# A change to a kernel

A Trainium2 kernel in raw Bass. Each change is traced through the code before it is run; then its result is given, and at the end why.

## The inputs

From the reference program:

~~~python
D_MODEL = 2048
BATCH = 1
SEQ = 256
DEPTH = 2
N_A_LAYERS = max(1, DEPTH // 2)
N_B_LAYERS = DEPTH - N_A_LAYERS
D_SGU = D_MODEL
SGU_CHUNK = 128
SGU_GROUPS = 16
SGU_GROUP_DIM = D_SGU // SGU_GROUPS
HEAD_DIM = 128
N_HEADS = D_MODEL // HEAD_DIM
MOBA_BLOCK = 256
MOBA_TOPK = 3
Q_CHUNK = 8
D_FF = -(-8 * D_MODEL // (3 * 256)) * 256
EPS = 1e-6
kernel_name = "yoco_sgu_moba_hybrid"
_drawn_inputs = setup_inputs
def setup_inputs(seed: int = 0) -> dict:
    key = jax.random.key(seed)
    ks = iter(jax.random.split(key, 32))
    f32 = jnp.float32
    nrm = lambda shape, scale: jax.random.normal(next(ks), shape, f32) * scale
    gain = lambda shape: 1.0 + 0.02 * jax.random.normal(next(ks), shape, f32)
    return {
        "x": jax.random.normal(next(ks), (BATCH, SEQ, D_MODEL), f32),
        "a_norm": gain((N_A_LAYERS, D_MODEL)),
        "a_w_in": nrm((N_A_LAYERS, D_MODEL, 2 * D_SGU), D_MODEL ** -0.5),
        "a_ln_g": gain((N_A_LAYERS, D_SGU)),
        "a_ln_b": nrm((N_A_LAYERS, D_SGU), 0.02),
        "a_w_s": nrm((N_A_LAYERS, SGU_GROUPS, SGU_CHUNK, SGU_CHUNK), SGU_CHUNK ** -0.5),
        "a_b_s": gain((N_A_LAYERS, SGU_GROUPS, SGU_CHUNK)),
        "a_w_out": nrm((N_A_LAYERS, D_SGU, D_MODEL), D_SGU ** -0.5),
        "kv_norm": gain((D_MODEL,)),
        "w_k": nrm((D_MODEL, D_MODEL), D_MODEL ** -0.5),
        "w_v": nrm((D_MODEL, D_MODEL), D_MODEL ** -0.5),
        "k_norm": gain((HEAD_DIM,)),
        "b_norm": gain((N_B_LAYERS, D_MODEL)),
        "b_w_q": nrm((N_B_LAYERS, D_MODEL, D_MODEL), D_MODEL ** -0.5),
        "b_q_norm": gain((N_B_LAYERS, HEAD_DIM)),
        "b_w_o": nrm((N_B_LAYERS, D_MODEL, D_MODEL), D_MODEL ** -0.5),
        "ffn_norm": gain((DEPTH, D_MODEL)),
        "ffn_w_gate": nrm((DEPTH, D_MODEL, D_FF), D_MODEL ** -0.5),
        "ffn_w_up": nrm((DEPTH, D_MODEL, D_FF), D_MODEL ** -0.5),
        "ffn_w_down": nrm((DEPTH, D_FF, D_MODEL), D_FF ** -0.5),
    }
def setup_inputs(seed=0):
    import zlib
    import numpy as np
    out = dict(_drawn_inputs(seed))
    spreads = {}
    factors = {'a_norm': 3.049,
     'a_ln_g': 7.11,
     'a_ln_b': 6.998,
     'a_b_s': 4.636,
     'kv_norm': 8.0,
     'k_norm': 8.0,
     'b_norm': 8.0,
     'b_q_norm': 8.0,
     'ffn_norm': 3.37}
    for name, (base, spread) in spreads.items():
        noise = np.random.default_rng([zlib.crc32(name.encode()), seed]).standard_normal(out[name].shape)
        drawn = base * np.exp(spread * noise) if base else spread * noise
        out[name] = __import__('jax').numpy.asarray(drawn.astype(out[name].dtype))
    for name, factor in factors.items():
        out[name] = (out[name] * factor).astype(out[name].dtype)
    return out
~~~

## The kernel

This version passes the check below. Parts that the changes do not touch are left out, as marked.

~~~python
from contextlib import ExitStack
import concourse.bass as bass
from concourse import mybir
F32 = mybir.dt.float32
F32R = mybir.dt.float32r
ACT = mybir.ActivationFunctionType
ALU = mybir.AluOpType
AX_X = mybir.AxisListType.X
P = 128
CH = 512
HG = 2
RAW = 4
RING = 4
EPS = 1e-6
NEG = -1e30
class Tally:
# ... lines 17 to 24 left out
    def wait(self):
        count = self.base + self.n
        self.engine.wait_ge(self.sem, count if self.i is None else self.i * self.per + count)
    def enter(self, i, per, first=0):
# ... lines 29 to 33 left out
def yoco_kernel(nc, x, a_norm, a_w_in, a_ln_g, a_ln_b, a_w_s, a_b_s, a_w_out, kv_norm, w_k, w_v, k_norm,
                b_norm, b_w_q, b_q_norm, b_w_o, ffn_norm, ffn_w_gate, ffn_w_up, ffn_w_down, out):
    _, S, D = x.shape
    F = ffn_w_gate.shape[2]
    G = a_w_s.shape[1]
    TT = S // P
    KB = D // P
    FB = F // P
    NC = D // CH
    NF = F // CH
    HPC = CH // P
# ... lines 45 to 48 left out
    hg_before, slot_before = {}, {}
    hg, slots = 0, [0] * RAW
    for name, units, kb in PHASES:
        hg_before[name], slot_before[name] = hg, list(slots)
        hg += units * kb // HG
        per_body = (1 if kb == KB else 2) * kb // (2 * HG)
        for g in range(units * kb // (2 * HG)):
# ... lines 56 to 61 stand in the diff
    w_gate_k = [ffn_w_gate[n, :, :].rearrange("(k p) n -> p k n", p=P) for n in range(2)]
    w_up_k = [ffn_w_up[n, :, :].rearrange("(k p) n -> p k n", p=P) for n in range(2)]
    w_down_k = [ffn_w_down[n, :, :].rearrange("(k p) n -> p k n", p=P) for n in range(2)]
    w_v_k = w_v.rearrange("(k p) n -> p k n", p=P)
    w_k_k = w_k.rearrange("(k p) n -> p k n", p=P)
    w_q_k = b_w_q[0, :, :].rearrange("(k p) n -> p k n", p=P)
    w_o_k = b_w_o[0, :, :].rearrange("(k p) n -> p k n", p=P)
    x_tiles = x[0, :, :].rearrange("(t p) n -> p t n", p=P)
    out_tiles = out[0, :, :].rearrange("(t p) n -> p t n", p=P)
    with ExitStack() as ctx:
# ... lines 72 to 76 left out
        w_hi = sb("w_hi", [P, RING, HG, CH], F32R)
        w_lo = sb("w_lo", [P, RING, HG, CH], F32R)
        a_hi = sb("a_hi", [P, KB, S], F32R)
        a_lo = sb("a_lo", [P, KB, S], F32R)
        res = sb("res", [P, TT, D], F32)
        stage = sb("stage", [P, TT, CH], F32)
        ident = sb("ident", [P, P], F32)
        junk_b = sb("junk_b", [P, CH], mybir.dt.bfloat16)
        gains = sb("gains", [P, 6 * KB], F32)
# ... lines 86 to 97 left out
        A_NORM, KV_NORM, B_NORM, FFN0, FFN1, B_S = (n * KB for n in range(6))
        with ExitStack() as part:
# ... lines 100 to 102 left out
            ln_gain = sb("ln_gain", [P, D], F32, part)
            ln_bias = sb("ln_bias", [P, D], F32, part)
            w_sT = sb("w_sT", [P, G, P], F32, part)
            u_nat = sb("u_nat", [P, TT, CH], F32, part)
        with ExitStack() as part:
            w_s_nat = sb("w_s_nat", [P, G, P], F32, part)
            junk_a = sb("junk_a", [P, D], F32, part)
            rows = sb("rows", [6 * KB, P], F32, part)
# ... lines 111 to 113 left out
        with ExitStack() as part:
            o_hi = sb("o_hi", [P, KB, S], F32R, part)
            o_lo = sb("o_lo", [P, KB, S], F32R, part)
# ... lines 117 to 119 left out
            kT = sb("kT", [P, HPC, S], F32, part)
            qT = sb("qT", [P, HPC, S], F32, part)
            sq_nat = sb("sq_nat", [P, TT, HPC, P], F32, part)
            mask = sb("mask", [P, 3, P], F32, part)
            score = sb("score", [P, 3, P], F32, part)
            prob = sb("prob", [P, 3, P], F32, part)
# ... lines 126 to 131 stand in the diff
        w_used = sem("w_used")
        staged = sem("staged")
        transposed = sem("transposed")
        lhs_hi = sem("lhs_hi")
        lhs_lo = sem("lhs_lo")
        res_saved = sem("res_saved")
        x_landed = [sem(f"x_landed{c}") for c in range(NC)]
        rows_landed, ws_landed, ln_landed = sem("rows_landed"), sem("ws_landed"), sem("ln_landed")
        hgain_landed = sem("hgain_landed")
        ident_ready, mask_ready, ws_masked = sem("ident_ready"), sem("mask_ready"), sem("ws_masked")
        rows_transposed, gains_ready = sem("rows_transposed"), sem("gains_ready")
# ... lines 143 to 152 left out
        scored, maxed, exped = sem("scored"), sem("maxed"), sem("exped")
        probT_done, probT_ready, pv_done, head_out = sem("probT_done"), sem("probT_ready"), sem("pv_done"), sem("head_out")
# ... lines 155 to 157 left out
        @block.sync
        def _(sp):
            def load(slot, src, prev_hg):
# ... lines 161 to 175 stand in the diff
                load_unit(w_in_u, i * CH, i * 8 + hg_before["u"])
            with sp.Fori(0, NC) as i:
                load_unit(w_out_k, i * CH, i * 8 + hg_before["wout"])
            def gate_up(layer):
                base = hg_before[f"gu{layer}"]
# ... lines 181 to 183 left out
            def down(layer):
                base = hg_before[f"down{layer}"]
                per = FB // 4
                for c0 in range(0, NC, 2):
                    for g in range(2 * per):
                        hg0 = base + c0 * FB // HG + 2 * g
                        back = 2 if g < 2 and c0 else 6
# ... lines 191 to 195 left out
            base = hg_before["qkv"]
            load_unit(w_v_k, 0, base, after_down=True)
            load_unit(w_k_k, 0, base + 8)
            load_unit(w_q_k, 0, base + 16)
            with sp.Fori(1, NC) as i:
# ... lines 201 to 207 stand in the diff
            for c in range(NC):
                sp.wait_ge(staged, batches["out"] + c + 1 - NC)
                sp.dma_start(out_tiles[:, :, c * CH:(c + 1) * CH], res[:, :, c * CH:(c + 1) * CH])\
                    .then_inc(stored, 16)
            sp.wait_ge(stored, 16 * NC)
        @block.gpsimd
        def _(pool):
# ... lines 215 to 220 left out
            pool.wait_ge(ws_landed, 16)
            nc.gpsimd.affine_select(out=w_s_nat[:, :, :], in_=w_s_nat[:, :, :], compare_op=ALU.is_ge, fill=0.0,
                                    base=0, pattern=[[0, G], [-1, P]], channel_multiplier=1).then_inc(ws_masked, 1)
            def inverse_root(dst, src, scale, eps, done):
                step.inc(nc.gpsimd.tensor_scalar(dst, src, scale, eps, ALU.mult, ALU.add))
                step.wait()
                nc.gpsimd.tensor_tensor(dst, dst, power[:, 0:dst.shape[1]], ALU.pow).then_inc(done, 1)
# ... lines 228 to 240 left out
            def head_norms(i):
                for n, (scale, eps) in enumerate(((1.0 / P, EPS), (1.0, EPS * P))):
                    pool.wait_ge(kq_ss, i * 2 + (n + 1))
                    src = head_ss[:, n, :, :].rearrange("p t h -> p (t h)")
                    dst = head_rs[:, n, :, :].rearrange("p t h -> p (t h)")
# ... lines 246 to 250 left out
        def _(act):
            step = Tally(act, act_step)
            slot_n = list(slot_before["v"])
            def split(m, j, slot_count=None, gain=None):
# ... lines 255 to 257 left out
                if not (isinstance(m, int) and m < RING):
                    act.wait_ge(w_used, m - (RING - 1))
                src = raw[:, raw_slot, (j % 2) * HG:(j % 2 + 1) * HG, :]
                dst = w_hi[:, j % RING, :, :]
                if gain is None:
                    nc.scalar.activation(dst, src, ACT.Copy).then_inc(hi_split, 1)
                    return
                for k in range(HG):
                    kb = HG * (j % (KB // HG)) + k
# ... lines 267 to 269 left out
            def unit(m0, counts, hooks, j0=0, n=KB // HG, gain=None):
                for j in range(n):
                    split(m0 + j, j0 + j, counts[j // 2], gain)
                    for work in hooks.get(j, ()):
                        work()
            def landed(units, i=None, per=1, n=0):
                return [((slot_n[s] + n + 1) * 16) if i is None else i * (16 * per) + (slot_n[s] + n + 1) * 16
                        for s in range(RAW)]
# ... lines 278 to 293 stand in the diff
                act.wait_ge(staged, b + 1 - NC)
                nc.scalar.activation(res[:, :, c * CH:(c + 1) * CH], stage[:, :, :], ACT.Copy)
                step.inc(nc.scalar.activation(junk_b[:, :], stage[:, 0, :], ACT.Square,
                                              accum_out=sums[:, n, 0, c:c + 1]))
# ... lines 298 to 316 stand in the diff
                for t in range(TT):
                    ins = nc.scalar.activation(v_nat[:, t, c * CH:(c + 1) * CH], acc[c % 2][t][:, :],
# ... lines 319 to 324 stand in the diff
                    ins = nc.scalar.activation(junk_a[:, :], res[:, t, :], ACT.Square,
                                               accum_out=sums[:, 0, t, 0:1])
                    if t < TT - 1:
# ... lines 328 to 335 stand in the diff
                for n, bank in enumerate((tr[0], tr[1], acc[2][0], acc[2][1])):
                    ins = nc.scalar.activation(w_sT[:, 4 * n:4 * n + 4, :].rearrange("p g s -> p (g s)"),
                                               bank[:, :], ACT.Copy)
                ins.then_inc(wsT_ready, 1)
            def read_u(c):
                act.wait_ge(w_used, hg_before["u"] + 8 * (c + 1))
                if c:
                    act.wait_ge(staged, c)
# ... lines 344 to 359 left out
            def gate_up(layer, norm, last_save, last_lhs):
                base, b0 = hg_before[f"gu{layer}"], batches[f"h{layer}"]
                def read_gate(i):
                    act.wait_ge(w_used, i * 16 + (base + 8))
# ... lines 364 to 407 left out
            def read_val(i):
                act.wait_ge(w_used, i * 24 + (base + 8))
# ... lines 410 to 414 left out
            def read_kq(i, n):
                act.wait_ge(w_used, i * 24 + (base + 16 + 8 * n))
                dst = (k_nat, q_nat)[n]
                for t in range(TT):
                    ins = nc.scalar.activation(dst[:, t, :, :].rearrange("p h d -> p (h d)"), acc[1 + n][t][:, :],
                                               ACT.Copy, scale=rstd[:, 2, t:t + 1])
                ins.then_inc(kq_raw, 1)
                act.wait_ge(kq_raw, i * 2 + (n + 1))
                if n == 0:
                    if not isinstance(i, int):
                        act.wait_ge(kq_ss, i * 2)
                else:
                    act.wait_ge(kq_ss, i * 2 + 1)
                nc.scalar.activation(sq_nat[:, :, :, :].rearrange("p t h d -> p (t h d)"),
                                     dst[:, :, :, :].rearrange("p t h d -> p (t h d)"), ACT.Square)\
                    .then_inc(kq_squared, 1)
            def take_kqT(i, n):
                act.wait_ge(kq_transposed, i * 2 + (n + 1))
                dst = (kT, qT)[n]
                for j in range(2):
                    ins = nc.scalar.activation(dst[:, 2 * j:2 * j + 2, :].rearrange("p h s -> p (h s)"),
                                               tr[j][:, :], ACT.Copy, scale=head_gain[:, n:n + 1])
                ins.then_inc(kq_ready, 1)
            def exps(i, h):
                act.wait_ge(maxed, i * HPC + (h + 1))
                for t, (a, b) in enumerate(((0, 1), (1, 3))):
                    ins = nc.scalar.activation(prob[:, a:b, :].rearrange("p n s -> p (n s)"),
                                               score[:, a:b, :].rearrange("p n s -> p (n s)"), ACT.Exp,
                                               bias=neg_max[:, t:t + 1], accum_out=row_sum[:, t:t + 1])
                ins.then_inc(exped, 1)
            def take_probT(i, h):
                act.wait_ge(probT_done, i * HPC + (h + 1))
                nc.scalar.activation(probT[:, :, :].rearrange("p n s -> p (n s)"), tr[1][:, 0:3 * P], ACT.Copy)\
                    .then_inc(probT_ready, 1)
            def o_hi_part(i):
                lhs_hi_part(i + batches["o"], o_hi, i * HPC)
# ... lines 451 to 457 left out
            def qkv_body(i, first):
                ii = None if first else i
                hooks = {} if first else attention_hooks(i - 1)
                hooks[3] = [lambda: save_chunk(2, NC - 1, batches["x2"] + NC - 1)] if first else [lambda: read_kq(i - 1, 1)]
                if first:
# ... lines 463 to 469 stand in the diff
            qkv_body(0, True)
# ... lines 471 to 490 stand in the diff
            down(1)
        @block.vector
        def _(dve):
            step = Tally(dve, dve_step)
            def split(m, j, gain=None):
                dve.wait_ge(hi_split, m + 1)
                src = raw[:, j // 2 % RAW, (j % 2) * HG:(j % 2 + 1) * HG, :]
                hi, lo = w_hi[:, j % RING, :, :].bitcast(F32), w_lo[:, j % RING, :, :]
                if gain is None:
                    nc.vector.tensor_tensor(lo, src, hi, ALU.subtract).then_inc(lo_split, 1)
                    return
                for k in range(HG):
                    kb = HG * (j % (KB // HG)) + k
                    ins = nc.vector.scalar_tensor_tensor(
                        out=lo[:, k, :], in0=src[:, k, :], scalar=gains[:, gain + kb:gain + kb + 1],
                        in1=hi[:, k, :], op0=ALU.mult, op1=ALU.subtract)
                ins.then_inc(lo_split, 1)
            def unit(m0, hooks, j0=0, n=KB // HG, gain=None):
                for j in range(n):
# ... lines 510 to 527 stand in the diff
            def add_residual(phase, n_hg, c, b, saved, in_place=False):
                dve.wait_ge(w_used, hg_before[phase] + n_hg * (c + 1))
                if not in_place:
                    dve.wait_ge(transposed, b)
                    if saved:
                        dve.wait_ge(res_saved, saved)
                for t in range(TT):
                    old = res[:, t, c * CH:(c + 1) * CH]
                    ins = nc.vector.tensor_tensor(old if in_place else stage[:, t, :], acc[c % 2][t][:, :], old,
                                                  ALU.add)
                ins.then_inc(staged, 1)
            def total_squares(n, saved):
# ... lines 540 to 547 stand in the diff
            def v_stats(c):
                dve.wait_ge(v_ready, c + 1)
                for t in range(TT):
                    step.inc(nc.vector.bn_stats(ln_stats[:, t, c, :], v_nat[:, t, c * CH:(c + 1) * CH]))
                if c == NC - 1:
                    step.wait()
                    for t in range(TT):
                        ins = nc.vector.bn_aggr(ln_mv[:, t, :], ln_stats[:, t, :, :].rearrange("p c s -> p (c s)"))
                    ins.then_inc(mv_ready, 1)
            def layer_norm(c):
                dve.wait_ge(ln_rstd_ready, 1)
                dve.wait_ge(ln_landed, 32)
# ... lines 560 to 570 left out
            def gate(c):
# ... lines 572 to 574 left out
                for t in range(TT):
                    for g in range(HPC):
                        cols = slice(g * P, (g + 1) * P)
                        col = B_S + HPC * c + g
                        ins = nc.vector.scalar_tensor_tensor(
# ... lines 580 to 587 stand in the diff
                else:
                    hooks = {5: [lambda c=c: layer_norm(c)],
                             7: [lambda c=c: gate(c - 1),
                                 lambda c=c: lhs_lo_part(batches["gated"] + c - 1, g_hi, g_lo, HPC * (c - 1))]}
                unit(hg_before["u"] + 8 * c, hooks)
# ... lines 593 to 600 left out
            def gate_up(layer, norm, first_hooks):
                base, b0 = hg_before[f"gu{layer}"], batches[f"h{layer}"]
                def hidden(i, u_end):
                    dve.wait_ge(w_used, u_end)
# ... lines 605 to 609 left out
                    ins.then_inc(staged, 1)
# ... lines 611 to 641 left out
            def square_sums(i, n):
                dve.wait_ge(kq_squared, i * 2 + (n + 1))
                nc.vector.tensor_reduce(head_ss[:, n, :, :], sq_nat[:, :, :, :], AX_X, ALU.add).then_inc(kq_ss, 1)
            def norm_heads(i, n):
                dve.wait_ge(kq_rs, i * 2 + (n + 1))
                nat = (k_nat, q_nat)[n][:, :, :, :].rearrange("p t h d -> p (t h) d")
                rs = head_rs[:, n, :, :].rearrange("p t (h a) -> p (t h) a", a=1).to_broadcast([P, TT * HPC, P])
                nc.vector.tensor_tensor(nat, nat, rs, ALU.mult).then_inc(kq_normed, 1)
            def maxima(i, h):
                dve.wait_ge(scored, i * HPC + (h + 1))
                step.inc(nc.vector.tensor_tensor(score[:, :, :].rearrange("p n s -> p (n s)"), tr[0][:, 0:3 * P],
                                                 mask[:, :, :].rearrange("p n s -> p (n s)"), ALU.add))
                step.wait()
                for t, (a, b) in enumerate(((0, 1), (1, 3))):
                    ins = nc.vector.tensor_reduce(neg_max[:, t:t + 1], score[:, a:b, :].rearrange("p n s -> p (n s)"),
                                                  AX_X, ALU.max, negate=True)
                ins.then_inc(maxed, 1)
            def head_output(i, h):
                dve.wait_ge(exped, i * HPC + (h + 1))
                step.inc(nc.vector.reciprocal(row_inv[:, :], row_sum[:, :]))
                step.wait()
                dve.wait_ge(pv_done, i * HPC + (h + 1))
                if h == 0:
# ... lines 665 to 671 stand in the diff
                lhs_lo_part(i + batches["o"], o_hi, o_lo, i * HPC)
            def attention_hooks(i):
                hooks = {4: [lambda: square_sums(i, 1)], 6: [lambda: norm_heads(i, 1)], 11: [lambda: maxima(i, 0)]}
                for h in range(HPC):
                    hooks[14 + 3 * h] = [lambda h=h: head_output(i, h)]
# ... lines 677 to 680 left out
            def qkv_body(i, first):
# ... lines 682 to 689 left out
                for n, gain in enumerate((KV_NORM, KV_NORM, B_NORM)):
                    unit(i * 24 + (base + 8 * n),
                         {j - 8 * n: f for j, f in hooks.items() if 8 * n <= j < 8 * n + 8}, gain=gain)
            qkv_body(0, True)
            dve.wait_ge(mask_ready, 2)
            with dve.Fori(1, NC) as i:
# ... lines 696 to 715 stand in the diff
                    lambda: lhs_lo_part(batches["x3"] + NC - 1, a_hi, a_lo, HPC * (NC - 1), FFN1)]})
            down(1, hidden)
# ... lines 718 to 769 stand in the diff
            ins.then_inc(wsT_done, 1)
            def mix(c):
                pe.wait_ge(ln_done, c + 1)
                if c == 0:
                    pe.wait_ge(wsT_ready, 1)
                pe.wait_ge(lhs_lo, batches["gated"] + c)
# ... lines 776 to 789 left out
            last = batches["gated"] + NC - 1
# ... lines 791 to 794 left out
            with pe.Fori(1, NC // 2) as i:
                for s in range(2):
                    pe.wait_ge(staged, i * 2 + (batches["x1"] - NC + s - 1))
                    unit(i * 16 + (hg_before["wout"] + 8 * s), g_hi, g_lo, s,
                         {3: [lambda s=s: transpose_batch(i * 2 + (batches["x1"] + s - 1))]})
            def gate_up(layer):
                base, b0 = hg_before[f"gu{layer}"], batches[f"h{layer}"]
                with pe.Fori(0, NF) as i:
                    pe.wait_ge(staged, i + (b0 - 1 - NC))
                    unit(i * 16 + base, a_hi, a_lo, 0, {3: [lambda: transpose_batch(i + (b0 - 1))]}, {0: b0 - 1, 6: b0})
                    pe.wait_ge(staged, i + (b0 - NC))
                    unit(i * 16 + (base + 8), a_hi, a_lo, 1)
                    pe.wait_ge(silu_ready, i + (NF * layer + 1))
            def down(layer):
# ... lines 809 to 811 left out
                pe.wait_ge(staged, b0 - NC)
                unit(base + n, h_hi, h_lo, 1, {3: [lambda: transpose_batch(b0)]} if layer == 0 else {}, j0=n, n=n)
                with pe.Fori(1, NC // 2) as i:
                    for s in range(2):
                        pe.wait_ge(staged, i * 2 + (b0 - NC + s - 1))
                        unit(i * 2 * n + (base + n * s), h_hi, h_lo, s,
                             {3: [lambda s=s: transpose_batch(i * 2 + (b0 + s - 1))]} if layer == 0 else {},
                             j0=n * s, n=n)
            gate_up(0)
            down(0)
            def transpose_heads(i, n):
                pe.wait_ge(kq_normed, i * 2 + (n + 1))
                if n == 0:
                    pe.wait_ge(lhs_lo, i + batches["o"])
                else:
                    pe.wait_ge(kq_ready, i * 2 + 1)
                nat = (k_nat, q_nat)[n]
                for h in range(HPC):
                    for t in range(TT):
                        at = h % 2 * S + t * P
                        ins = nc.tensor.transpose(tr[h // 2][:, at:at + P], nat[:, t, h, :], ident[:, :])
                ins.then_inc(kq_transposed, 1)
            def scores(i, h):
# ... lines 835 to 846 stand in the diff
            def values(i, h):
                pe.wait_ge(probT_ready, i * HPC + (h + 1))
# ... lines 849 to 865 stand in the diff
                for n in range(3):
                    if not isinstance(i, int):
                        if n == 0:
# ... lines 869 to 871 left out
                    elif n < 2:
                        pe.wait_ge(staged, batches["x2"] + 3 + n - NC)
                    unit(i * 24 + (base + 8 * n), a_hi, a_lo, n,
                         {j - 8 * n: f for j, f in hooks.items() if 8 * n <= j < 8 * n + 8}, lhs_waits if n == 0 else {})
            b_last = batches["x2"] + NC - 1
# ... lines 877 to 901 stand in the diff
        "b_norm", "b_w_q", "b_q_norm", "b_w_o", "ffn_norm", "ffn_w_gate", "ffn_w_up", "ffn_w_down"]
def kernel(**inputs):
    import numpy as _np
# ... lines 905 to 909 left out
    for name in _INS:
        a = _np.ascontiguousarray(inputs[name])
        arrays[f"in_{name}_dram"] = a
        args.append(nc.dram_tensor(f"in_{name}_dram", a.shape, _mybir.dt.from_np(a.dtype), kind="ExternalInput").ap())
    shape = tuple(inputs["x"].shape)
    args.append(nc.dram_tensor("out_0_dram", shape, _mybir.dt.float32, kind="ExternalOutput").ap())
# ... lines 916 to 918 left out
~~~

## The check

Each version is built for the chip and then run in the instruction-level simulator with its race detector on. The run must end, and the outputs must be finite and agree with the reference within bounds. A version can fail by a data race, a semaphore race, a deadlock, NaN or inf, wrong values, a read of memory that it has not written, or a refusal by the build. The simulator fills memory that was never written with NaN and refuses most reads of bytes that still belong to an earlier tile. The race detector takes semaphore waits and drains, with what follows from them, as order. Queue order serves between TensorE's matmuls and transposes, except in the row-tile case below; on another engine it does not order a compute instruction's write after an earlier compute instruction's read, whatever the distance. It also counts as data races, when nothing orders them, two engines on one PSUM bank and 32-partition quadrant, reads included; two matmuls from different row tiles of one tiling mode into one bank and quadrant; and two Pool instructions in which different Q7 cores both read or both write the same 16 partitions, the cores being counted from each operand's start partition. A wait on an engine's compute instruction covers its earlier compute instructions. Most reads of SBUF or PSUM bytes last written under another tensor's name are refused, padding included.

## Change 1, to the kernel above

~~~diff
--- before.py
+++ after.py
@@ -56,6 +56,7 @@
             slots[g % per_body % RAW] += 1
     batches = {"x": 0, "gated": NC, "x1": 2 * NC, "h0": 3 * NC, "x2": 3 * NC + NF, "o": 4 * NC + NF,
                "x3": 5 * NC + NF, "h1": 6 * NC + NF, "out": 6 * NC + 2 * NF}
+    WO_FIRST = [(0, 0), (0, 1), (0, 2), (1, 0), (1, 1), (1, 2), (0, 3), (1, 3)]
     w_in_v = a_w_in[0, :, D:2 * D].rearrange("(k p) n -> p k n", p=P)
     w_in_u = a_w_in[0, :, 0:D].rearrange("(k p) n -> p k n", p=P)
     w_out_k = a_w_out[0, :, :].rearrange("(k p) n -> p k n", p=P)
@@ -126,6 +127,7 @@
             probT = sb("probT", [P, 3, P], F32, part)
         acc = [[ctx.enter_context(nc.psum_tensor(f"acc{s}_{t}", [P, CH], F32)) for t in range(TT)] for s in range(3)]
         tr = [ctx.enter_context(nc.psum_tensor(f"tr{j}", [P, CH], F32)) for j in range(2)]
+        x_banks = [tr, acc[2], acc[1], tr]
         raw_landed = [sem(f"raw_landed{s}") for s in range(RAW)]
         hi_split = sem("hi_split")
         lo_split = sem("lo_split")
@@ -161,15 +163,20 @@
                 if prev_hg is not None:
                     sp.wait_ge(lo_split, prev_hg)
                 sp.dma_start(raw[:, slot, :, :], src).then_inc(raw_landed[slot], 16)
-            def load_unit(w, col, hg0, first=False, after_down=False):
+            def load_unit(w, col, hg0, after_down=False):
                 for j in range(KB // 4):
-                    back = None if first else (2 if after_down and j < 2 else 6)
-                    load(j, w[:, 4 * j:4 * j + 4, bass.ds(col, CH)],
-                         None if back is None else hg0 + 2 * j - back)
-            for c in range(NC):
+                    back = 2 if after_down and j < 2 else 6
+                    load(j, w[:, 4 * j:4 * j + 4, bass.ds(col, CH)], hg0 + 2 * j - back)
+            for n, v in enumerate((a_norm[0, :], kv_norm, b_norm[0, :], ffn_norm[0, :], ffn_norm[1, :])):
+                sp.dma_start(rows[n * KB:(n + 1) * KB, :], v.rearrange("(k p) -> k p", p=P)).then_inc(rows_landed, 16)
+            sp.dma_start(rows[5 * KB:6 * KB, :], a_b_s[0, :, :]).then_inc(rows_landed, 16)
+            def load_x(c):
                 sp.dma_start(res[:, :, c * CH:(c + 1) * CH], x_tiles[:, :, c * CH:(c + 1) * CH])\
                     .then_inc(x_landed[c], 16)
-            load_unit(w_in_v, 0, 0, first=True)
+            for j, chunks in enumerate(((0,), (1, 2), (3,), ())):
+                for c in chunks:
+                    load_x(c)
+                load(j, w_in_v[:, 4 * j:4 * j + 4, 0:CH], None)
             with sp.Fori(1, NC) as i:
                 load_unit(w_in_v, i * CH, i * 8)
             with sp.Fori(0, NC) as i:
@@ -201,7 +208,9 @@
                 load_unit(w_v_k, i * CH, i * 24 + base)
                 load_unit(w_k_k, i * CH, i * 24 + (base + 8))
                 load_unit(w_q_k, i * CH, i * 24 + (base + 16))
-            with sp.Fori(0, NC) as i:
+            for n, (c, g) in enumerate(WO_FIRST):
+                load(n % RAW, w_o_k[:, 4 * g:4 * g + 4, c * CH:(c + 1) * CH], hg_before["wo"] + 2 * n - 6)
+            with sp.Fori(2, NC) as i:
                 load_unit(w_o_k, i * CH, i * 8 + hg_before["wo"])
             gate_up(1)
             down(1)
@@ -278,16 +287,16 @@
             def advance(units):
                 for s in range(RAW):
                     slot_n[s] += units
-            def lhs_hi_part(b, hi, kb, gain=None):
+            def lhs_hi_part(b, hi, kb, gain=None, banks=tr):
                 act.wait_ge(transposed, b + 1)
                 for j in range(2):
                     if gain is None:
                         dst = hi[:, bass.ds(kb + 2 * j, 2), :].rearrange("p k s -> p (k s)")
-                        ins = nc.scalar.activation(dst, tr[j][:, :], ACT.Copy)
+                        ins = nc.scalar.activation(dst, banks[j][:, :], ACT.Copy)
                     else:
                         for k in range(2):
                             kk = kb + 2 * j + k
-                            ins = nc.scalar.activation(hi[:, kk, :], tr[j][:, k * S:(k + 1) * S], ACT.Copy,
+                            ins = nc.scalar.activation(hi[:, kk, :], banks[j][:, k * S:(k + 1) * S], ACT.Copy,
                                                        scale=gains[:, gain + kk:gain + kk + 1])
                 ins.then_inc(lhs_hi, 1)
             def save_chunk(n, c, b):
@@ -298,19 +307,13 @@
                 step.wait()
                 nc.scalar.activation(junk_b[:, :], stage[:, 1, :], ACT.Square,
                                      accum_out=sums[:, n, 1, c:c + 1]).then_inc(res_saved, 1)
-            for n, v in enumerate((a_norm[0, :], kv_norm, b_norm[0, :], ffn_norm[0, :], ffn_norm[1, :])):
-                act.dma_start(rows[n * KB:(n + 1) * KB, :], v.rearrange("(k p) -> k p", p=P)).then_inc(rows_landed, 16)
-            act.dma_start(rows[5 * KB:6 * KB, :], a_b_s[0, :, :]).then_inc(rows_landed, 16)
-            act.dma_start(w_s_nat[:, :, :], a_w_s[0, :, :, :].rearrange("g t s -> t g s")).then_inc(ws_landed, 16)
-            act.dma_start(ln_gain[:, :], a_ln_g[0, :].partition_broadcast(P)).then_inc(ln_landed, 16)
-            act.dma_start(ln_bias[:, :], a_ln_b[0, :].partition_broadcast(P)).then_inc(ln_landed, 16)
             act.dma_start(head_gain[:, 0:1], k_norm.rearrange("(p a) -> p a", a=1)).then_inc(hgain_landed, 16)
             act.dma_start(head_gain[:, 1:2], b_q_norm[0, :].rearrange("(p a) -> p a", a=1)).then_inc(hgain_landed, 16)
             act.wait_ge(rows_transposed, 1)
-            nc.scalar.activation(gains[:, :], acc[2][0][:, 0:6 * KB], ACT.Copy).then_inc(gains_ready, 1)
+            nc.scalar.activation(gains[:, :], acc[0][0][:, 0:6 * KB], ACT.Copy).then_inc(gains_ready, 1)
             act.wait_ge(gains_ready, 1)
-            for c in range(NC):
-                lhs_hi_part(c, a_hi, HPC * c, A_NORM)
+            def x_hi_part(c):
+                lhs_hi_part(c, a_hi, HPC * c, A_NORM, x_banks[c])
             def read_v(c):
                 act.wait_ge(w_used, hg_before["v"] + 8 * (c + 1))
                 act.wait_ge(rstd_ready, 1)
@@ -319,6 +322,9 @@
                                                ACT.Gelu_apprx_tanh, scale=rstd[:, 0, t:t + 1])
                 ins.then_inc(v_ready, 1)
             def x_squares():
+                act.dma_start(w_s_nat[:, :, :], a_w_s[0, :, :, :].rearrange("g t s -> t g s")).then_inc(ws_landed, 16)
+                act.dma_start(ln_gain[:, :], a_ln_g[0, :].partition_broadcast(P)).then_inc(ln_landed, 16)
+                act.dma_start(ln_bias[:, :], a_ln_b[0, :].partition_broadcast(P)).then_inc(ln_landed, 16)
                 for t in range(TT):
                     for c in range(NC):
                         act.wait_ge(x_landed[c], 16)
@@ -328,8 +334,11 @@
                         step.inc(ins)
                         step.wait()
                 ins.then_inc(sums_ready, 1)
+            x_hi_part(0)
             for c in range(NC):
-                unit(hg_before["v"] + 8 * c, landed(NC, n=c), {3: [lambda c=c: read_v(c - 1) if c else x_squares()]})
+                hooks = {3: [lambda c=c: read_v(c - 1)]} if c else {
+                    0: [lambda: x_hi_part(1)], 1: [lambda: x_hi_part(2)], 2: [lambda: x_hi_part(3)], 3: [x_squares]}
+                unit(hg_before["v"] + 8 * c, landed(NC, n=c), hooks)
             advance(NC)
             def take_wsT():
                 act.wait_ge(wsT_done, 1)
@@ -463,7 +472,7 @@
                     hooks[7] = [lambda: lhs_hi_part(batches["x2"] + NC - 1, a_hi, HPC * (NC - 1))]
                     act.wait_ge(hgain_landed, 32)
                 hooks[11] = [lambda: read_val(i)] + hooks.get(11, [])
-                hooks[19] = [lambda: read_kq(i, 0)] + hooks.get(19, [])
+                hooks[19] = hooks.get(19, []) + [lambda: read_kq(i, 0)]
                 for n, gain in enumerate((KV_NORM, KV_NORM, B_NORM)):
                     unit(i * 24 + (base + 8 * n), landed(0, ii, 3, n),
                          {j - 8 * n: f for j, f in hooks.items() if 8 * n <= j < 8 * n + 8}, gain=gain)
@@ -471,20 +480,19 @@
             with act.Fori(1, NC) as i:
                 qkv_body(i, False)
             advance(3 * NC)
-            for c in range(NC):
-                if c == 0:
-                    def last_attention():
-                        read_kq(NC - 1, 1)
-                        for n in range(2):
-                            take_kqT(NC - 1, n)
-                        for h in range(HPC):
-                            exps(NC - 1, h)
-                            take_probT(NC - 1, h)
-                    hooks = {3: [last_attention, lambda: o_hi_part(NC - 1)]}
-                else:
-                    hooks = {3: [lambda c=c: save_chunk(3, c - 1, batches["x3"] + c - 1)],
-                             7: [lambda c=c: lhs_hi_part(batches["x3"] + c - 1, a_hi, HPC * (c - 1), FFN1)]}
-                unit(hg_before["wo"] + 8 * c, landed(NC, n=c), hooks)
+            g = NC - 1
+            hooks = {3: [lambda: read_kq(g, 1)], 4: [lambda: take_kqT(g, 0)], 6: [lambda: take_kqT(g, 1)]}
+            for h in range(HPC):
+                hooks[7 + 2 * h] = [lambda h=h: exps(g, h)]
+                hooks[8 + 2 * h] = [lambda h=h: take_probT(g, h)]
+            hooks[15] = [lambda: o_hi_part(g)]
+            unit(hg_before["wo"], [16 * (slot_n[n % RAW] + n // RAW + 1) for n in range(len(WO_FIRST))], hooks, n=16)
+            def x3(c):
+                return [lambda: save_chunk(3, c, batches["x3"] + c)]
+            def x3_hi(c):
+                return [lambda: lhs_hi_part(batches["x3"] + c, a_hi, HPC * c, FFN1)]
+            unit(hg_before["wo"] + 16, landed(NC, n=2), {3: x3(0), 7: x3_hi(0) + x3(1)})
+            unit(hg_before["wo"] + 24, landed(NC, n=3), {3: x3_hi(1) + x3(2), 7: x3_hi(2)})
             advance(NC)
             gate_up(1, 3, lambda: save_chunk(3, NC - 1, batches["x3"] + NC - 1),
                     lambda: lhs_hi_part(batches["x3"] + NC - 1, a_hi, HPC * (NC - 1), FFN1))
@@ -510,18 +518,18 @@
                     split(m0 + j, j0 + j, gain)
                     for work in hooks.get(j, ()):
                         work()
-            def lhs_lo_part(b, hi, lo, kb, gain=None):
+            def lhs_lo_part(b, hi, lo, kb, gain=None, banks=tr):
                 dve.wait_ge(lhs_hi, b + 1)
                 for j in range(2):
                     if gain is None:
                         h = hi[:, bass.ds(kb + 2 * j, 2), :].rearrange("p k s -> p (k s)").bitcast(F32)
                         dst = lo[:, bass.ds(kb + 2 * j, 2), :].rearrange("p k s -> p (k s)")
-                        ins = nc.vector.tensor_tensor(dst, tr[j][:, :], h, ALU.subtract)
+                        ins = nc.vector.tensor_tensor(dst, banks[j][:, :], h, ALU.subtract)
                     else:
                         for k in range(2):
                             kk = kb + 2 * j + k
                             ins = nc.vector.scalar_tensor_tensor(
-                                out=lo[:, kk, :], in0=tr[j][:, k * S:(k + 1) * S],
+                                out=lo[:, kk, :], in0=banks[j][:, k * S:(k + 1) * S],
                                 scalar=gains[:, gain + kk:gain + kk + 1], in1=hi[:, kk, :].bitcast(F32),
                                 op0=ALU.mult, op1=ALU.subtract)
                 ins.then_inc(lhs_lo, 1)
@@ -540,8 +548,8 @@
                 dve.wait_ge(res_saved, saved)
                 nc.vector.tensor_reduce(rstd[:, n, :], sums[:, n, :, :], AX_X, ALU.add).then_inc(ms_ready, 1)
             dve.wait_ge(gains_ready, 1)
-            for c in range(NC):
-                lhs_lo_part(c, a_hi, a_lo, HPC * c, A_NORM)
+            def x_lo_part(c):
+                lhs_lo_part(c, a_hi, a_lo, HPC * c, A_NORM, x_banks[c])
             def x_squares():
                 dve.wait_ge(sums_ready, 1)
                 nc.vector.tensor_copy(rstd[:, 0, :], sums[:, 0, :, 0]).then_inc(ms_ready, 1)
@@ -580,8 +588,11 @@
                             out=stage[:, t, cols], in0=tr[t][:, cols], scalar=gains[:, col:col + 1],
                             in1=u_nat[:, t, cols], op0=ALU.add, op1=ALU.mult)
                 ins.then_inc(staged, 1)
+            x_lo_part(0)
             for c in range(NC):
-                unit(hg_before["v"] + 8 * c, {3: [x_squares]} if c == 0 else {5: [lambda c=c: v_stats(c - 1)]})
+                hooks = {5: [lambda c=c: v_stats(c - 1)]} if c else {
+                    0: [lambda: x_lo_part(1)], 1: [lambda: x_lo_part(2)], 2: [lambda: x_lo_part(3)], 4: [x_squares]}
+                unit(hg_before["v"] + 8 * c, hooks)
             for c in range(NC):
                 if c == 0:
                     hooks = {5: [lambda: v_stats(NC - 1)], 7: [lambda: layer_norm(0)]}
@@ -665,7 +676,7 @@
                     dve.wait_ge(transposed, i + batches["o"])
                     dve.wait_ge(res_saved, 2 * NC)
                 for t in range(TT):
-                    ins = nc.vector.tensor_scalar(stage[:, t, h * P:(h + 1) * P], tr[0][:, t * P:(t + 1) * P],
+                    ins = nc.vector.tensor_scalar(stage[:, t, h * P:(h + 1) * P], tr[1][:, t * P:(t + 1) * P],
                                                   row_inv[:, t:t + 1], None, ALU.mult)
                 ins.then_inc(staged if h == HPC - 1 else head_out, 1)
             def o_lo_part(i):
@@ -696,20 +707,19 @@
                 step.enter(i, 2 * HPC, first=1)
                 qkv_body(i, False)
                 step.leave(NC)
-            def last_attention():
-                square_sums(NC - 1, 1)
-                norm_heads(NC - 1, 1)
-                for h in range(HPC):
-                    maxima(NC - 1, h)
-                    head_output(NC - 1, h)
-                o_lo_part(NC - 1)
-            for c in range(NC):
-                if c == 0:
-                    hooks = {3: [last_attention]}
-                else:
-                    hooks = {3: [lambda c=c: add_residual("wo", 8, c - 1, batches["x3"] + c - 1, 2 * NC + c - 1)],
-                             7: [lambda c=c: lhs_lo_part(batches["x3"] + c - 1, a_hi, a_lo, HPC * (c - 1), FFN1)]}
-                unit(hg_before["wo"] + 8 * c, hooks)
+            g = NC - 1
+            hooks = {4: [lambda: square_sums(g, 1)], 5: [lambda: norm_heads(g, 1)]}
+            for h in range(HPC):
+                hooks.setdefault(7 + 2 * h, []).append(lambda h=h: maxima(g, h))
+                hooks[9 + 2 * h] = [lambda h=h: head_output(g, h)]
+            hooks[15].append(lambda: o_lo_part(g))
+            unit(hg_before["wo"], hooks, n=16)
+            def x3(c):
+                return [lambda: add_residual("wo", 8, c, batches["x3"] + c, 2 * NC + c)]
+            def x3_lo(c):
+                return [lambda: lhs_lo_part(batches["x3"] + c, a_hi, a_lo, HPC * c, FFN1)]
+            unit(hg_before["wo"] + 16, {3: x3(0), 7: x3_lo(0) + x3(1)})
+            unit(hg_before["wo"] + 24, {3: x3_lo(1) + x3(2), 7: x3_lo(2)})
             hidden = gate_up(1, 3, {
                 3: [lambda: add_residual("wo", 8, NC - 1, batches["x3"] + NC - 1, 3 * NC - 1)],
                 7: [lambda: total_squares(3, 3 * NC),
@@ -718,52 +728,56 @@
             add_residual("down1", FB // HG, NC - 1, 0, 0, in_place=True)
         @block.tensor
         def _(pe):
+            def half_group(m, hi, lo, s, j, slot, n):
+                pe.wait_ge(lo_split, m + 1)
+                for k in range(HG):
+                    kb = HG * j + k
+                    for t in range(TT):
+                        tok = slice(t * P, (t + 1) * P)
+                        nc.tensor.matmul(acc[s][t][:, :], hi[:, kb, tok], w_hi[:, slot, k, :],
+                                         start=kb == 0, stop=False)
+                        nc.tensor.matmul(acc[s][t][:, :], hi[:, kb, tok], w_lo[:, slot, k, :],
+                                         start=False, stop=False)
+                        ins = nc.tensor.matmul(acc[s][t][:, :], lo[:, kb, tok], w_hi[:, slot, k, :],
+                                               start=False, stop=kb == HG * n - 1)
+                ins.then_inc(w_used, 1)
             def unit(m0, hi, lo, s, hooks={}, lhs_waits={}, j0=0, n=KB // HG):
                 for j in range(n):
                     if j in lhs_waits:
                         pe.wait_ge(lhs_lo, lhs_waits[j])
-                    pe.wait_ge(lo_split, m0 + j + 1)
-                    for k in range(HG):
-                        kb, slot = HG * j + k, (j0 + j) % RING
-                        first, last = kb == 0, kb == HG * n - 1
-                        for t in range(TT):
-                            tok = slice(t * P, (t + 1) * P)
-                            nc.tensor.matmul(acc[s][t][:, :], hi[:, kb, tok], w_hi[:, slot, k, :],
-                                             start=first, stop=False)
-                            nc.tensor.matmul(acc[s][t][:, :], hi[:, kb, tok], w_lo[:, slot, k, :],
-                                             start=False, stop=False)
-                            ins = nc.tensor.matmul(acc[s][t][:, :], lo[:, kb, tok], w_hi[:, slot, k, :],
-                                                   start=False, stop=last)
-                    ins.then_inc(w_used, 1)
+                    half_group(m0 + j, hi, lo, s, j, (j0 + j) % RING, n)
                     for work in hooks.get(j, ()):
                         work()
-            def transpose_batch(b, src=None):
+            def transpose_batch(b, src=None, banks=tr):
                 if src is None:
                     pe.wait_ge(staged, b + 1 - NC)
-                if not (isinstance(b, int) and b == 0):
                     pe.wait_ge(lhs_lo, b)
                 for j in range(2):
                     for k in range(2):
                         for t in range(TT):
                             blk = slice((2 * j + k) * P, (2 * j + k + 1) * P)
                             from_ = stage[:, t, blk] if src is None else src[:, t, blk]
-                            ins = nc.tensor.transpose(tr[j][:, k * S + t * P:k * S + (t + 1) * P], from_, ident[:, :])
+                            ins = nc.tensor.transpose(banks[j][:, k * S + t * P:k * S + (t + 1) * P], from_, ident[:, :])
                 ins.then_inc(transposed, 1)
             pe.wait_ge(ident_ready, 1)
             pe.wait_ge(rows_landed, 6 * 16)
-            nc.tensor.transpose(acc[2][0][:, 0:6 * KB], rows[:, :], ident[0:6 * KB, 0:6 * KB]).then_inc(rows_transposed, 1)
-            for c in range(NC):
+            nc.tensor.transpose(acc[0][0][:, 0:6 * KB], rows[:, :], ident[0:6 * KB, 0:6 * KB]).then_inc(rows_transposed, 1)
+            def transpose_x(c):
                 pe.wait_ge(x_landed[c], 16)
-                transpose_batch(c, res[:, :, c * CH:(c + 1) * CH])
-            pe.wait_ge(lhs_lo, NC)
-            unit(hg_before["v"], a_hi, a_lo, 0)
+                if c == NC - 1:
+                    pe.wait_ge(lhs_lo, 1)
+                transpose_batch(c, res[:, :, c * CH:(c + 1) * CH], x_banks[c])
+            transpose_x(0)
+            pe.wait_ge(gains_ready, 1)
+            unit(hg_before["v"], a_hi, a_lo, 0,
+                 {0: [lambda: transpose_x(1)], 1: [lambda: transpose_x(2)], 3: [lambda: transpose_x(3)]},
+                 {0: 1, 2: 2, 4: 3, 6: 4})
             unit(hg_before["v"] + 8, a_hi, a_lo, 1)
             with pe.Fori(1, NC // 2) as i:
                 for s in range(2):
                     pe.wait_ge(v_ready, i * 2 + (s - 1))
                     unit(i * 16 + (hg_before["v"] + 8 * s), a_hi, a_lo, s)
             pe.wait_ge(ws_masked, 1)
-            pe.wait_ge(gains_ready, 1)
             for n, bank in enumerate((tr[0], tr[1], acc[2][0], acc[2][1])):
                 for g in range(4):
                     ins = nc.tensor.transpose(bank[:, g * P:(g + 1) * P], w_s_nat[:, 4 * n + g, :], ident[:, :])
@@ -835,12 +849,14 @@
                 if h == 0:
                     pe.wait_ge(kq_ready, i * 2 + 2)
                 else:
-                    pe.wait_ge(head_out, i * (HPC - 1) + h)
+                    pe.wait_ge(maxed, i * HPC + h)
                 nc.tensor.matmul(tr[0][:, 0:P], qT[:, h, 0:P], kT[:, h, 0:P], start=True, stop=True)
                 nc.tensor.matmul(tr[0][:, P:3 * P], qT[:, h, P:2 * P], kT[:, h, 0:2 * P],
                                  start=True, stop=True).then_inc(scored, 1)
             def transpose_probs(i, h):
                 pe.wait_ge(exped, i * HPC + (h + 1))
+                if h:
+                    pe.wait_ge(head_out, i * (HPC - 1) + h)
                 for n in range(3):
                     ins = nc.tensor.transpose(tr[1][:, n * P:(n + 1) * P], prob[:, n, :], ident[:, :])
                 ins.then_inc(probT_done, 1)
@@ -849,17 +865,16 @@
                 if h == 0:
                     pe.wait_ge(val_ready, i + 1)
                 v = [val[:, t, bass.ds(i * CH + h * P, P)] for t in range(TT)]
-                nc.tensor.matmul(tr[0][:, 0:P], probT[:, 0, :], v[0], start=True, stop=True)
-                nc.tensor.matmul(tr[0][:, P:2 * P], probT[:, 1, :], v[0], start=True, stop=False)
-                nc.tensor.matmul(tr[0][:, P:2 * P], probT[:, 2, :], v[1], start=False, stop=True).then_inc(pv_done, 1)
+                nc.tensor.matmul(tr[1][:, 0:P], probT[:, 0, :], v[0], start=True, stop=True)
+                nc.tensor.matmul(tr[1][:, P:2 * P], probT[:, 1, :], v[0], start=True, stop=False)
+                nc.tensor.matmul(tr[1][:, P:2 * P], probT[:, 2, :], v[1], start=False, stop=True).then_inc(pv_done, 1)
             def attention_hooks(i):
-                hooks = {3: [lambda: transpose_heads(i, 0)], 5: [lambda: transpose_heads(i, 1)], 7: [lambda: scores(i, 0)]}
+                hooks = {3: [lambda: transpose_heads(i, 0)], 5: [lambda: transpose_heads(i, 1)]}
                 for h in range(HPC):
+                    hooks.setdefault(7 + 3 * h, []).append(lambda h=h: scores(i, h))
                     hooks[9 + 3 * h] = [lambda h=h: transpose_probs(i, h)]
                     hooks[10 + 3 * h] = [lambda h=h: values(i, h)]
-                    if h < HPC - 1:
-                        hooks[10 + 3 * h].append(lambda h=h: scores(i, h + 1))
-                hooks[20] = [lambda: transpose_batch(i + batches["o"])]
+                hooks[21] = [lambda: transpose_batch(i + batches["o"])]
                 return hooks
             base = hg_before["qkv"]
             def qkv_body(i, hooks, lhs_waits):
@@ -877,25 +892,29 @@
             qkv_body(0, {3: [lambda: transpose_batch(b_last)]}, {0: b_last, 6: b_last + 1})
             with pe.Fori(1, NC) as i:
                 qkv_body(i, attention_hooks(i - 1), {})
-            def last_attention():
-                g = NC - 1
-                transpose_heads(g, 1)
-                for h in range(HPC):
-                    scores(g, h)
-                    transpose_probs(g, h)
-                    values(g, h)
-                transpose_batch(batches["o"] + g)
-            last_o = batches["o"] + NC - 1
+            g = NC - 1
+            hooks = {1: [lambda: transpose_heads(g, 0)], 2: [lambda: transpose_heads(g, 1)]}
+            for h in range(HPC):
+                hooks.setdefault(3 + 2 * h, []).append(lambda h=h: scores(g, h))
+                hooks[4 + 2 * h] = [lambda h=h: transpose_probs(g, h)]
+                hooks.setdefault(5 + 2 * h, []).insert(0, lambda h=h: values(g, h))
+            hooks[11].append(lambda: transpose_batch(batches["o"] + g))
+            pe.wait_ge(lhs_lo, batches["o"] + g)
             pe.wait_ge(val_ready, NC)
-            unit(hg_before["wo"], o_hi, o_lo, 0,
-                 {1: [lambda: transpose_heads(NC - 1, 0)], 3: [last_attention]}, {0: last_o, 6: last_o + 1})
             pe.wait_ge(kq_raw, 2 * NC - 1)
-            unit(hg_before["wo"] + 8, o_hi, o_lo, 1, {3: [lambda: transpose_batch(batches["x3"])]})
-            with pe.Fori(1, NC // 2) as i:
-                for s in range(2):
-                    pe.wait_ge(staged, i * 2 + (batches["x3"] - NC + s - 1))
-                    unit(i * 16 + (hg_before["wo"] + 8 * s), o_hi, o_lo, s,
-                         {3: [lambda s=s: transpose_batch(i * 2 + (batches["x3"] + s - 1))]})
+            for n, (c, kg) in enumerate(WO_FIRST):
+                if kg == 3 and c == 0:
+                    pe.wait_ge(lhs_lo, batches["o"] + NC)
+                for j in range(2):
+                    half_group(hg_before["wo"] + 2 * n + j, o_hi, o_lo, c, 2 * kg + j, (2 * n + j) % RING, KB // HG)
+                    for work in hooks.get(2 * n + j, ()):
+                        work()
+            def x3(c):
+                return [lambda: transpose_batch(batches["x3"] + c)]
+            pe.wait_ge(staged, batches["x3"] - NC + 1)
+            unit(hg_before["wo"] + 16, o_hi, o_lo, 0, {3: x3(0), 7: x3(1)})
+            pe.wait_ge(staged, batches["x3"] - NC + 2)
+            unit(hg_before["wo"] + 24, o_hi, o_lo, 1, {3: x3(2)})
             gate_up(1)
             down(1)
 _INS = ["x", "a_norm", "a_w_in", "a_ln_g", "a_ln_b", "a_w_s", "a_b_s", "a_w_out", "kv_norm", "w_k", "w_v", "k_norm",
~~~

### Trace

1. The hunks, in order.
- Setup: adds `WO_FIRST`, 8 pairs (c, g), and `x_banks = [tr, acc[2], acc[1], tr]`.
- SP: rows loads move from ACT to SP; x chunk loads are interleaved with the four first `w_in_v` loads; the first two "wo" units are loaded in `WO_FIRST` order, with `Fori(2, NC)` after them.
- ACT: `lhs_hi_part` gains `banks`; gains are read from `acc[0][0]`; the large DMAs move into `x_squares`; `x_hi_part(0)` precedes unit v0 and parts 1, 2, 3 become hooks 0, 1, 2 of v0, with x_squares at 3; read_kq(i, 0) goes after the other hooks of 19; the "wo" unit becomes n=16 with attention hooks.
- DVE: the same shape, with `x_lo_part` at hooks 0, 1, 2 and x_squares at 4; `head_output` reads `tr[1]`; the "wo" part is rebuilt.
- PE: `half_group` is factored out; `transpose_batch` gains `banks`; `transpose_x` 1, 2, 3 are hooks 0, 1, 3 of unit v0; scores wait on `maxed`, transpose_probs on `head_out`, `values` writes `tr[1]`; the o transpose moves to hook 21; "wo" runs in `WO_FIRST` order.

2. SP prologue. Six rows loads give `rows_landed` 96, which is the PE wait `6 * 16`. Then come x0, slot 0, x1, x2, slot 1, x3, slot 2, slot 3. None waits on another engine, so all of these transfers can land. `rows` is written before the PE reads it. The unit for i=1 waits for `lo_split` at 8 + 0 - 6 = 2 and later values, and it blocks nothing in v0.

3. PE opening. The rows transpose writes `acc[0][0]`. `transpose_x(0)` waits for `x_landed[0]` and writes `tr`, so `transposed` = 1. Could the first matmul into `acc[0][0]` overtake the ACT read of the gains? `pe.wait_ge(gains_ready, 1)` stands before the unit, and the ACT read carries that increment. Ordered.

4. Banks of the x batches. Batch 1 writes `acc[2]`, batch 2 `acc[1]`, batch 3 `tr`. Batch 3 reuses `tr` from batch 0; `pe.wait_ge(lhs_lo, 1)` covers the DVE read, which itself follows `lhs_hi` 1 and hence the ACT read. `acc[1]` is next written by unit v1, after `lhs_waits` 6: 4 has required all four lo parts. The bank reuse holds.

5. Semaphore trace of unit v0 with m0 = 0 (the SP loads of this phase use hg0 = i * 8, so "v" starts at 0). PE order: wait `lhs_lo` 1, half_group 0 (waits `lo_split` 1), transpose_x(1) gives `transposed` 2, half_group 1 (`lo_split` 2), transpose_x(2) gives 3, wait `lhs_lo` 2, half_group 2 (`lo_split` 3), half_group 3 (`pe.wait_ge(lo_split, m + 1)` = 4), and only then transpose_x(3), which gives `transposed` 4.

6. ACT order in the same unit. Its `unit` calls `split(m0 + j, ...)` and then `hooks.get(j, ())`. So: x_hi_part(0) (`transposed` 1), split 0 (`hi_split` 1), x_hi_part(1) (`transposed` 2), split 1 (`hi_split` 2), x_hi_part(2) (`transposed` 3), split 2 (`hi_split` 3), x_hi_part(3), then split 3. Here x_hi_part(3) opens with `act.wait_ge(transposed, b + 1)`, which is 4.

7. DVE order. x_lo_part(0), split 0 (`lo_split` 1), x_lo_part(1), split 1 (2), x_lo_part(2), split 2 (3), x_lo_part(3), which waits for `lhs_hi` 4, then split 3, which waits for `hi_split` 4.

8. Question: can each early value be reached? `transposed` 1 needs only DMA and `ident_ready`. `hi_split` 1 and `lo_split` 1 follow; half_group 0 runs; `transposed` reaches 2. x_hi_part(1) and split 1 on ACT, then x_lo_part(1) and split 1 on DVE, give `lo_split` 2; half_group 1 runs and transpose_x(2) gives `transposed` 3. x_hi_part(2) and split 2 give `hi_split` 3; DVE gives `lhs_lo` 3 and `lo_split` 3. half_group 2 runs. So far all proceeds.

9. Question: who brings `transposed` to 4? On PE it is transpose_x(3), registered under key 3, behind half_group 3. That needs `lo_split` 4. The only `lo_split` increments are in the DVE `split`, one per half group; the fourth is split 3, which waits for `hi_split` 4. That increment is in ACT split 3, which ACT issues after x_hi_part(3). x_hi_part(3) waits for `transposed` 4. The circle is closed: PE waits on DVE, DVE on ACT, ACT on PE. DVE also has x_lo_part(3) in front of its split 3, waiting for `lhs_hi` 4 from the same blocked ACT part.

10. Could something else raise `transposed`? Its increment is printed only in `transpose_batch`; the rows transpose raises `rows_transposed`, and the four x batches come first in the PE stream. Could a later ACT instruction pass the waiting one? The Trainium skill, on PSUM, calls the ScalarE queue strict FIFO, and all the waits stand in one instruction stream, so split 3 cannot pass the wait. The omitted lines in ACT `split` come before its increment and cannot supply the missing transpose. The PE `unit` and `half_group` are printed in full.

11. Nothing before the stop looks like a race. `w_hi` slots 0 to 2 are first writes. The ACT reads of `acc[2]` and `acc[1]` follow `transposed`; the DVE reads follow `lhs_hi`. PE matmuls meanwhile touch only `acc[0]`. `a_hi` blocks 0 to 3 are read by half groups 0 and 1 after `lhs_lo` 1, blocks 4 to 7 by 2 and 3 after `lhs_lo` 2.

12. Later places, briefly. Scores for head h wait for `maxed`, so `tr[0]` has been read by then; transpose_probs waits for `head_out` before it overwrites `tr[1]`. In "wo", the o batch goes to PE after half group 11, while the ACT o_hi_part is at 15 and the consumer (0, 3) starts at half group 12. ACT split 15 needs only `w_used` for half group 12 or earlier, and half groups 12 and later wait for `lhs_lo` at `batches["o"] + NC`. ACT split 15 must therefore wait for `w_used` base + 12, which is half groups 0 to 11, all done before that wait. No circle is found there. None of this is reached.

13. Weighing: the wait circle in v0 depends on program order alone, so it is met on every schedule, early, with no race before it. The forecast is a hang: ACT stuck on `transposed` 4, PE on `lo_split` 4, DVE on `lhs_hi` 4.

Verdict before the run: it deadlocks (chance of passing: 2 in 100).

### Result

The version deadlocked.

~~~text
DeadlockException: Deadlock detected!
simulate(): machine quiescent with 56 timeline(s) still parked — deadlock:
  core 0 I-2405: parked on SemWait { wait: SyncWait { sync_type: semaphore, id: 109, ant_name: Some("lhs_hi"), wait_mode: sem_ge_imm, wait_value: Some(4), wait_reg: None }, receive_overhead_ns: 7 }
  core 0 I-3994: parked on SemWait { wait: SyncWait { sync_type: semaphore, id: 105, ant_name: Some("lo_split"), wait_mode: sem_ge_imm, wait_value: Some(4), wait_reg: None }, receive_overhead_ns: 29 }
[cut]
~~~

## Trying a fix

Step 9 found it. `lhs_hi` 4 is DVE's wait in `x_lo_part(3)`; the immediate `lo_split` 4 is PE's in `half_group` 3; ACT's `transposed` 4 is cut. `transpose_x(3)` must precede that half group, so key 2 serves and ACT's order stays.

~~~diff
--- before.py
+++ after.py
@@ -771,5 +771,5 @@
             pe.wait_ge(gains_ready, 1)
             unit(hg_before["v"], a_hi, a_lo, 0,
-                 {0: [lambda: transpose_x(1)], 1: [lambda: transpose_x(2)], 3: [lambda: transpose_x(3)]},
+                 {0: [lambda: transpose_x(1)], 1: [lambda: transpose_x(2)], 2: [lambda: transpose_x(3)]},
                  {0: 1, 2: 2, 4: 3, 6: 4})
             unit(hg_before["v"] + 8, a_hi, a_lo, 1)
~~~

After half group 2, which needs only `lo_split` 3, PE raises `transposed` to 4, so `x_hi_part(3)` and both splits 3 can run. The wait for `lhs_lo` 1 still protects `tr`, and no count changes. The rebuilt "wo" waits recount without a circle: ACT split 15 needs the first twelve half groups. The left-out attention hooks are the remaining risk. Chance of passing: 88 in 100.

The patched version passed the check.

The run confirms the forecast: the circle is gone, and the left-out attention hooks showed no fault; it was not run on a chip. "which needs only `lo_split` 3" leaves out `lhs_lo` 2, set by `lhs_waits`. The patch cures the fault and drops no wait; it only puts `transpose_x(3)` ahead of half group 3 in the PE's order. Moving both `x_hi_part(3)` and `x_lo_part(3)` to key 3 would also break the circle, untested.

## Why change 1 failed

The deciding rule comes from the code: a wait holds back what its engine issues later, so a hook placed after a half group cannot supply what that half group needs. Before the change, all four x transposes and their hi and lo parts stood ahead of the unit, and no x transpose waited for `lo_split`. The Trainium skill's page on debugging hangs names an unsatisfiable set of semaphore waits as a cause of kernel hangs, so a chip would be expected to hang as well (not run).

The trace in hindsight. The forecast of a hang was right, and step 9 decided it.

Step 10 is loose in "The omitted lines in ACT `split` come before its increment": one gap follows the `hi_split` increment and its `return`, in the gain branch, which unit v0 does not enter. Step 12 says "Scores for head h wait for `maxed`" and "transpose_probs waits for `head_out`"; both hold only for h of 1 or more. Its "half group 12 or earlier" is also wrong: `w_used` at base + 12 covers half groups 0 to 11, as its next sentence says.

The passing run of the patched version bears out, for the simulator, the conclusions of steps 4, 11 and 12 that the banks are reused safely and that no second race or circle follows.

To carry over. When work is moved into per-index hooks on several engines, write out each engine's order around that index. Check that a producer hook placed after a step that waits is not itself needed, directly or through what the other engines must do first, to satisfy that wait.
